# A change to a kernel

A Trainium2 kernel in raw Bass. Each change is traced through the code before it is run; then its result is given, and at the end why.

## The inputs

From the reference program:

~~~python
D_MODEL = 1024
BATCH = 1
SEQ = 1024
DEPTH = 1
DEC_BATCH = 8
DEC_SEQ = 8
PAST_LEN = 8192
PAGE_SIZE = 128
D_PLE = 256
A_HEADS = 8
A_HEAD_DIM = 64
A_WIDTH = A_HEADS * A_HEAD_DIM
DECAY_LORA = 64
AAA_LORA = 64
GATE_LORA = 128
GN_EPS_RWKV = 64e-5
B_HEADS = 4
B_QK_DIM = 64
B_V_DIM = 128
B_QK_WIDTH = B_HEADS * B_QK_DIM
B_WIDTH = B_HEADS * B_V_DIM
RET_CHUNK = 128
ROPE_BASE = 10000.0
GN_EPS = 1e-5
MIX_WIDTH = A_WIDTH + B_WIDTH
SHIFT_WIDTH = 3 * A_WIDTH + DECAY_LORA + AAA_LORA + GATE_LORA
IN_WIDTH = SHIFT_WIDTH + 2 * B_QK_WIDTH + 2 * B_WIDTH
N_GROUPS = 4
EXPERTS_PER_GROUP = 4
N_EXPERTS = N_GROUPS * EXPERTS_PER_GROUP
D_EXPERT = 256
TOP_K_INNER = 2
DEEPNORM_ALPHA = (2 * DEPTH) ** 0.25
DEEPNORM_BETA = (8 * DEPTH) ** -0.25
LN_EPS = 1e-5
kernel_name = "hybrid_rwkv7_retention_hmoe_step"
~~~

The reference program's inputs, by name, type and shape:

~~~text
x_prompt: float32 [1, 1024, 1024]
x_sample: float32 [8, 8, 1024]
p_prompt: float32 [1, 1, 1024, 256]
p_sample: float32 [1, 8, 8, 256]
state_wkv: float32 [1, 8, 8, 64, 64]
state_shift: float32 [1, 8, 1024]
state_ret: float32 [1, 8, 4, 64, 128]
w_in: float32 [1, 1024, 3328]
mu_shift: float32 [1, 1792]
w_decay_up: float32 [1, 64, 512]
decay_base: float32 [1, 512]
w_aaa_up: float32 [1, 64, 512]
aaa_base: float32 [1, 512]
w_gate_up: float32 [1, 128, 512]
k_k: float32 [1, 512]
k_a: float32 [1, 512]
r_k: float32 [1, 8, 64]
lnx_g: float32 [1, 8, 64]
lnx_b: float32 [1, 8, 64]
ret_gn_g: float32 [1, 4, 128]
ret_gn_b: float32 [1, 4, 128]
w_out: float32 [1, 1024, 1024]
ln1_g: float32 [1, 1024]
ln1_b: float32 [1, 1024]
router_coarse_w: float32 [1, 1024, 4]
router_coarse_b: float32 [1, 4]
router_fine_w: float32 [1, 1024, 16]
router_fine_b: float32 [1, 16]
expert_w1: float32 [1, 16, 1024, 256]
expert_w3: float32 [1, 16, 1024, 256]
expert_w2: float32 [1, 16, 256, 1024]
ln2_g: float32 [1, 1024]
ln2_b: float32 [1, 1024]
w_ple: float32 [1, 256, 1024]
w_ple_gate: float32 [1, 1024, 1024]
ple_norm_g: float32 [1, 1024]
~~~

## The kernel

This version passes the check below. Parts that the changes do not touch are left out, as marked.

~~~python
from contextlib import ExitStack
import numpy as np
import concourse.bass as bass
from concourse import mybir
F32 = mybir.dt.float32
F16 = mybir.dt.float16
U32 = mybir.dt.uint32
I32 = mybir.dt.int32
ALU = mybir.AluOpType
ACT = mybir.ActivationFunctionType
AX = mybir.AxisListType.X
P = 128
D = 1024
KD = D // P
SEQ = 1024
DB, DS = 8, 8
PAST = 8192
D_PLE = 256
HA, NA = 8, 64
WA = HA * NA
HB, NK, NV = 4, 64, 128
# ... lines 22 to 30 left out
NT = SEQ // P
TILES = NT + 1
TS = DB * DS
ROWS = TILES * P
SAMPLE0 = 1 + SEQ
LEVELS = 7
LEVELS_S = 3
MASKED = 5
# ... lines 39 to 44 left out
MC_GRAM, MC_D, MC_M0, MC_LVL, MC_CDEC, MC_BLK, MC_N = 0, 512, 1024, 1152, 1152 + 7 * 128, 1152 + 7 * 128 + 2, 1152 + 7 * 128 + 10
# ... lines 46 to 53 left out
def shape_constants():
# ... lines 55 to 80 left out
    mc = np.zeros((2, P, MC_N), np.float32)
# ... lines 82 to 113 left out
    def __init__(self, nc, ctx, name, per, by=1, primed=False):
        self.sem = ctx.enter_context(nc.semaphore(name)) if ctx is not None else nc.alloc_semaphore(name)
        self.per, self.by, self.primed = per, by, primed
# ... lines 117 to 119 left out
    def at(self, t, j=None):
        return (t * self.per + (self.per if j is None else j) + (1 if self.primed else 0)) * self.by
def split_hi(act, hi, x, scale):
    return act.activation(hi, x, ACT.Copy, scale=scale)
def split_lo(dve, lo, x, scale, hi):
    return dve.scalar_tensor_tensor(lo, x, scale, hi, ALU.mult, ALU.subtract)
def project(nc, soft, x_all, w_mixed, w_plain, mu, proj, sorted_h, load_next):
    nb = 6
    per = 2 * TILES
# ... lines 129 to 132 left out
    with ExitStack() as ctx:
        def sb(name, shape, dt=F32):
            return ctx.enter_context(nc.sbuf_tensor("pj_" + name, shape, dt))
        def sem(name):
            return ctx.enter_context(nc.semaphore("pj_" + name))
# ... lines 138 to 143 left out
        bank = [ctx.enter_context(nc.psum_tensor(f"pj_ps{b}", [P, 512], F32)) for b in range(nb)]
# ... lines 145 to 161 left out
        with nc.Block() as block:
            @block.sync
            def _(sp):
# ... lines 165 to 173 left out
                def store(i, q, mixed):
                    b = q % nb
                    rows = proj[P * (q % TILES):P * (q % TILES) + P]
# ... lines 177 to 199 left out
            def _(pe):
                def two_slices(i, mixed):
                    width, s0 = wide[mixed], 0 if mixed else MIXED
                    for q in range(per):
# ... lines 204 to 213 left out
                        for k in range(KD):
                            if m == 0 and k % kp == 0:
                                pe.wait_ge(w_lo, (s0 + 2 * i + u) * pieces + k // kp + 1)
                            for n, (x, y) in enumerate(((xh, wh_m), (xh, wl_m), (xl, wh_m))):
                                mm = nc.tensor.matmul(bank[b][:, 0:width], x[:, m, k], packed(y, u, mixed)[:, k], start=(k == 0 and n == 0), stop=(k == KD - 1 and n == 2))
# ... lines 219 to 296 left out
class MixerConstants:
    def __init__(self, nc, ctx):
        def sb(name, shape):
            return ctx.enter_context(nc.sbuf_tensor("mx_" + name, shape, F32))
# ... lines 301 to 303 left out
        self.mc, self.mcs = sb("mc", [P, MC_N]), sb("mcs", [P, MC_N])
        self.ident = sb("ident", [P, P])
# ... lines 306 to 312 left out
def mixer(nc, const, proj, fconst, s0T_d, r0_d, yT_d, wkv_p, ret_p, wkv_s, ret_s):
    signals = []
    with ExitStack() as ctx:
        def sb(name, shape):
            return ctx.enter_context(nc.sbuf_tensor("mx_" + name, shape, F32))
        def two(name, shape):
            return [sb(f"{name}{u}", shape) for u in range(2)]
        def sig(name, per, by=1, primed=False):
            signals.append(Signal(nc, None, "mx_" + name, per, by, primed))
            return signals[-1]
        vec, wlo, wga, mc, mcs, ident = const.vec, const.wlo, const.wga, const.mc, const.mcs, const.ident
        halves = sb("halves", [P, 8])
        one = sb("one", [P, 1])
# ... lines 326 to 342 left out
        em = two("em", [P, HA // 2, DB])
# ... lines 344 to 349 left out
        arT = sb("arT", [P, HA // 2, 2, P])
        bT = sb("bT", [P, HA // 2, P])
        kT = sb("kT", [P, HA // 2, P])
        qT = sb("qT", [P, 4, P])
        kTr = sb("kTr", [P, 2, P])
        G = sb("G", [P, HA, 4, P])
        scT = sb("scT", [P, HB, P])
        ET_all, M_all, MT_all, X_all = (sb(n, [P, HA, P]) for n in ("ET", "M", "MT", "X"))
        ET, M, MT, X = ([z[:, 4 * g:4 * g + 4] for g in range(2)] for z in (ET_all, M_all, MT_all, X_all))
        X6 = X[1].rearrange("p a (c d) -> p (a c) d", d=64)
        wsb = sb("wsb", [P, HA, NA])
        usb = sb("usb", [P, HA, NA])
        S = sb("S", [P, HA // 2, NA])
        S0 = sb("S0", [P, HA // 2, 2, NA])
# ... lines 364 to 375 left out
        r0 = sb("r0", [P, DB, 2, NV])
        wTs = sb("wTs", [64, 2, 4, 2, TS])
        oTs = sb("oTs", [P, 2, 2, TS])
        B = [ctx.enter_context(nc.psum_tensor(f"mx_ps{b}", [P, 512], F32)) for b in range(8)]
# ... lines 380 to 397 left out
        gram_d = sig("gram_d", HA)
        sc_d = sig("sc_d", 2)
        s0_d = sig("s0_d", 2)
        m0_d = sig("m0_d", 4)
        m_d = sig("m_d", 2 * MASKED)
        mt_d = sig("mt_d", 2 * MASKED + 1)
        state_d = sig("state_d", 7, primed=True)
        ya_d = sig("ya_d", 11, primed=True)
        yb_d = sig("yb_d", 9)
        lora_a = sig("lora_a", 2)
        loraT_a = sig("loraT_a", 1)
        tz_a = sig("tz_a", 2)
        gate_a = sig("gate_a", 1)
# ... lines 411 to 416 stand in the diff
        sil_a = sig("sil_a", 1)
        sq_a = sig("sq_a", 2)
        yT_a = sig("yT_a", 2, primed=True)
        rn_g = sig("rn_g", 1)
        mt0_g = sig("mt0_g", 4)
        et_g = sig("et_g", 2 * MASKED)
        rs_g = sig("rs_g", 2)
        sil1_g = sig("sil1_g", 1)
        sil_g = sig("sil_g", 1)
        loraT_p = sig("loraT_p", 1)
# ... lines 427 to 432 stand in the diff
        x_p = sig("x_p", 2 * MASKED + 1)
        m_p = sig("m_p", 2 * MASKED)
# ... lines 435 to 447 left out
        sw_p = sig("sw_p", 1)
        sw_a = sig("sw_a", 4)
# ... lines 450 to 460 left out
        def later(t, n):
            return not isinstance(t, int) or t >= n
        @block.sync
        def _(sp):
            def load(t, u, k, sample=False):
                if later(t, 2):
                    sp.wait_ge(ya_d.sem, ya_d.at(t - 2, 4))
                    sp.nop(nofuse=True)
                sp.wait_ge(mix_d.sem, mix_d.at(t, 0))
                if sample:
                    rows = proj[SAMPLE0:SAMPLE0 + DB * (DS + 1)].rearrange("(b t) c -> b t c", b=DB)
                    sp.dma_start(sh[u][0:TS, :], rows[:, 1:, 0:SHIFT_W]).then_inc(rwkv_in[u].sem, 16)
                    sp.dma_start(past[0:TS, :], rows[:, :DS, IN_W:]).then_inc(rwkv_in[u].sem, 16)
                    sp.dma_start(curB[u][0:TS, :], rows[:, 1:, SHIFT_W:IN_W]).then_inc(ret_in[u].sem, 16)
# ... lines 475 to 480 left out
            def store(t):
                sp.wait_ge(yT_a.sem, yT_a.at(t))
# ... lines 483 to 486 left out
            sp.dma_start(r0[:], r0_d).then_inc(s0T_in.sem, 16)
# ... lines 488 to 495 left out
            sp.wait_ge(state_d.sem, state_d.at(NT - 1))
            sp.dma_start(wkv_p, S[:]).then_inc(st_out.sem, 16)
# ... lines 498 to 501 left out
            sp.dma_start(ret_s, r0[:]).then_inc(st_out.sem, 16)
# ... lines 503 to 508 left out
        def _(pe):
            mm = nc.tensor.matmul
# ... lines 511 to 516 stand in the diff
                nc.tensor.transpose(B[0][:, P:2 * P], sh[u][:, 3 * WA + P:3 * WA + 2 * P], ident[:]).then_inc(loraT_p.sem, 1)
            def f_z(t, u):
                pe.wait_ge(loraT_a.sem, loraT_a.at(t))
                mm(B[1][:], loraT[0:64, 0:P], wlo[0:64, :], start=True, stop=True).then_inc(z_p.sem, 1)
                mm(B[0][:], loraT[64:128, 0:P], wlo[64:128, :], start=True, stop=True).then_inc(z_p.sem, 1)
                pe.wait_ge(z_d.sem, z_d.at(t, 1))
                mm(B[1][:], loraT[:, P:2 * P], wga[:], start=True, stop=True).then_inc(z_p.sem, 1)
            def f_cum(t, u):
                pe.wait_ge(lwa_d.sem, lwa_d.at(t, 1))
                mm(B[0][:], fc[u][:, FC_TI:FC_TI + P], lw[:], start=True, stop=True).then_inc(cum_p.sem, 1)
                pe.wait_ge(gate_a.sem, gate_a.at(t))
                mm(B[1][:], fc[u][:, FC_TE:FC_TE + P], lw[:], start=True, stop=True).then_inc(cum_p.sem, 1)
                pe.wait_ge(exp_a.sem, exp_a.at(t, 2))
                for q in range(HA // 2):
                    m = mm(B[0][:, q * DB:(q + 1) * DB], lw[:, q * P:(q + 1) * P], fc[u][:, FC_SEL:FC_SEL + DB], start=True, stop=True)
                m.then_inc(cum_p.sem, 1)
            def turn(t, u):
                srcs = [(e2, scaled_d, 4), (bt[u], scaled_d, 1), (e1, scaled_d, 3), (kt[u], scaled_d, 2)]
                for n, (src, s, j) in enumerate(srcs):
                    pe.wait_ge(s.sem, s.at(t, j))
                    if n >= 2:
                        pe.wait_ge(turn_a.sem, turn_a.at(t, n - 1))
# ... lines 539 to 544 stand in the diff
                    src = rot[:, q * P:(q + 1) * P] if q < 2 else qh[:, (q - 2) * P:(q - 1) * P]
                    m = nc.tensor.transpose(B[2][:, q * P:(q + 1) * P], src, ident[:])
                m.then_inc(turn_p.sem, 1)
                pe.wait_ge(turn_a.sem, turn_a.at(t, 4))
# ... lines 549 to 602 stand in the diff
                        for h in range(4):
                            m = mm(B[4 + g][:, h * P:(h + 1) * P], MT[g][:, h], X[g][:, h], start=True, stop=True)
                        m.then_inc(m_p.sem, 1)
# ... lines 606 to 611 stand in the diff
                pe.wait_ge(m_d.sem, m_d.at(t, n))
                nc.tensor.nop(nofuse=True)
                for h in range(HA):
                    m = mm(B[2][hi, 64 * h:64 * h + 64], G[lo, h, 0, hi], M_all[lo, h, lo], start=True, stop=True)
                m.then_inc(x_p.sem, 1)
                pe.wait_ge(mt_d.sem, mt_d.at(t, n))
                pe.wait_ge(x_a.sem, x_a.at(t, n + 1))
                nc.tensor.nop(nofuse=True)
                for h in range(HA):
                    m = mm(B[6][lo, 64 * h:64 * h + 64], X6[hi, h], MT_all[hi, h, hi], start=True, stop=True)
                m.then_inc(mt_p.sem, 1)
            def chunk(t, u, i, sample, last):
                n = TS if sample else P
                vA, vB = sh[u], curB[u]
                pe.wait_ge(mt_d.sem, mt_d.at(t, 2 * last if sample else None))
                if not sample:
                    pe.wait_ge(state_d.sem, state_d.at(t, 0))
# ... lines 629 to 637 left out
                if not sample:
# ... lines 639 to 642 left out
                    pe.wait_ge(s0_d.sem, s0_d.at(t))
                pe.wait_ge(x_a.sem, x_a.at(t, 2 * last if sample else None))
                for h in range(HA):
                    q, r = h // 2, slice(64 * (h % 2), 64 * (h % 2) + 64)
                    o = B[2][0:n, h * NA:(h + 1) * NA]
                    if sample:
                        mm(o, wTs[0:64, h % 2, q, 0], ident[0:64, 0:64], start=True, stop=False)
                    elif h % 2 == 0:
                        mm(B[2][:, h * NA:(h + 2) * NA], arT[:, q, 0], S0[:, q], start=True, stop=False)
                    m = mm(o, G[0:n, h, 2, 0:n], vA[0:n, 2 * WA + h * NA:2 * WA + (h + 1) * NA], start=False, stop=sample or h % 2 == 1)
                m.then_inc(w_p.sem, 1)
                if later(t, 1):
                    turn_y(t - 1, 0)
                pe.wait_ge(w_a.sem, w_a.at(t))
                for h in range(HA):
                    m = mm(B[3][0:n, h * NA:(h + 1) * NA], MT[h // 4][0:n, h % 4, 0:n], wsb[0:n, h], start=True, stop=True)
                m.then_inc(u_p.sem, 1)
                if later(t, 1):
                    turn_y(t - 1, 1)
                if sample:
                    token_sums(vblk_d, vnew_p, kt[u], rv_spread, (0, 1))
                pe.wait_ge(u_a.sem, u_a.at(t))
                pe.wait_ge(m_d.sem, m_d.at(t, 2 * last - 2 if sample else None))
                if not sample:
                    for q in range(HA // 2):
                        cols, val = slice(q * P, (q + 1) * P), slice(2 * WA + q * P, 2 * WA + (q + 1) * P)
                        mm(B[5][:, cols], bt[u][:, cols], usb[:, 2 * q:2 * q + 2], start=True, stop=False)
                        m = mm(B[5][:, cols], kt[u][:, cols], vA[:, val], start=False, stop=True)
                    m.then_inc(ds_p.sem, 1)
                for h in range(HA):
                    q, r = h // 2, slice(64 * (h % 2), 64 * (h % 2) + 64)
                    o = B[4][0:n, h * NA:(h + 1) * NA]
                    if sample:
                        mm(o, wTs[0:64, h % 2, q, 1], ident[0:64, 0:64], start=True, stop=False)
                    elif h % 2 == 0:
                        mm(B[4][:, h * NA:(h + 2) * NA], arT[:, q, 1], S0[:, q], start=True, stop=False)
                    mm(o, G[0:n, h, 1, 0:n], usb[0:n, h], start=False, stop=False)
                    m = mm(o, G[0:n, h, 3, 0:n], vA[0:n, 2 * WA + h * NA:2 * WA + (h + 1) * NA], start=False, stop=sample or h % 2 == 1)
# ... lines 681 to 707 stand in the diff
                        pe.wait_ge(rnew_d.sem, 2 * n + q - 1)
                    for o in range(2):
                        h = 2 * q + o
                        m = mm(B[q][64 * o:64 * o + 64, :], kh[0][0:TS, h * NK:(h + 1) * NK], rv_spread[4 * n + h], start=True, stop=True)
# ... lines 712 to 721 left out
            def turn_y(t, n):
                s, b = ((yb_d, 1), (ya_d, 0))[n]
                if n == 0:
                    pe.wait_ge(exp_a.sem, exp_a.at(NT if later(t, NT - 1) and isinstance(t, int) else t + 2))
                pe.wait_ge(s.sem, s.at(t))
                pe.wait_ge(yT_a.sem, yT_a.at(t, 0))
                for q in range(4):
                    src = y[:, 8 * b + 2 * q:8 * b + 2 * q + 2].rearrange("p h d -> p (h d)")
                    m = nc.tensor.transpose(B[b][:, q * P:(q + 1) * P], src, ident[:])
                m.then_inc(yT_p.sem, 1)
            def start():
                const.wait(pe)
                pe.wait_ge(ret_in[0].sem, 32)
                f_loraT(0, 0)
                f_z(0, 0)
# ... lines 737 to 743 stand in the diff
                f_loraT(t + 1, 1 - u)
                level(t, 4)
                f_z(t + 1, 1 - u)
                level(t, 5)
                level6(t)
                pe.wait_ge(ret_in[1 - u].sem, (i + 1 + u) * 32)
                f_cum(t + 1, 1 - u)
# ... lines 751 to 760 stand in the diff
                token_sums(vblk_d, vnew_p, kt[0], rv_spread, (2, 3))
                token_sums(ublk_d, unew_p, bt[0], u_spread, range(4), vsum_d)
# ... lines 763 to 766 left out
        def _(act):
            fn = nc.scalar.activation
            cp = nc.scalar.copy
# ... lines 770 to 777 left out
            def f_loraT(t):
                act.wait_ge(loraT_p.sem, loraT_p.at(t))
                cp(loraT[:], B[0][:, 0:2 * P]).then_inc(loraT_a.sem, 1)
# ... lines 781 to 785 left out
            def f_gate(t, u):
                act.wait_ge(z_p.sem, z_p.at(t, 3))
                if later(t, 2):
                    act.wait_ge(ya_d.sem, ya_d.at(t - 2))
                cp(gate[u][:], B[1][:]).then_inc(gate_a.sem, 1)
            def f_exp(t, u):
                act.wait_ge(cum_p.sem, cum_p.at(t, 1))
                fn(e1[:], B[0][:], ACT.Exp).then_inc(exp_a.sem, 1)
                act.wait_ge(kk_d.sem, kk_d.at(t, 2))
                fn(e3[:], B[0][:], ACT.Exp, scale=-1.0).then_inc(exp_a.sem, 1)
                act.wait_ge(cum_p.sem, cum_p.at(t, 2))
                fn(e2[:], B[1][:], ACT.Exp).then_inc(exp_a.sem, 1)
                act.wait_ge(cum_p.sem, cum_p.at(t, 3))
                fn(em[u][:], B[0][:, 0:HA // 2 * DB].rearrange("p (q b) -> p q b", b=DB), ACT.Exp).then_inc(exp_a.sem, 1)
            def turn(t):
                outs = [(arT[:, :, 0], 2, 512), (bT[:], 3, 512), (arT[:, :, 1], 2, 512), (kT[:], 3, 512), (qT[:], 2, 512), (kTr[:], 3, 256)]
# ... lines 802 to 807 stand in the diff
                    act.wait_ge(x_p.sem, x_p.at(t, n))
                    if j > 1:
                        act.wait_ge(mt_p.sem, mt_p.at(t, n - 2))
                    cp(X[g][:], B[2 + g][:].rearrange("p (h t) -> p h t", t=P)).then_inc(x_a.sem, 1)
            def level6(t):
# ... lines 813 to 826 stand in the diff
                fn(sg[:], curB[u][:, 1024:1536], ACT.Tanh, scale=0.5).then_inc(sil_a.sem, 1)
            def tail(t, u, n, sample):
                if not sample:
                    silu_in(t, u)
                act.wait_ge(w_p.sem, w_p.at(t))
                cp(wsb[0:n], B[2][0:n].rearrange("p (h d) -> p h d", h=HA)).then_inc(w_a.sem, 1)
                if sample:
# ... lines 834 to 837 left out
                cp(usb[0:n], B[3][0:n].rearrange("p (h d) -> p h d", h=HA)).then_inc(u_a.sem, 1)
                if later(t, 1):
                    turn_y(t - 1, 1)
                act.wait_ge(yb_d.sem, yb_d.at(t, 3))
                fn(sq[:], y[:, 8:16].rearrange("p h d -> p (h d)"), ACT.Square).then_inc(sq_a.sem, 1)
            def square_a(t):
                act.wait_ge(ya_d.sem, ya_d.at(t, 3))
                fn(t2[:], y[:, 0:8].rearrange("p h d -> p (h d)"), ACT.Square).then_inc(sq_a.sem, 1)
            def turn_y(t, n):
# ... lines 847 to 849 left out
                cp(yT[:, 4 - 4 * n:8 - 4 * n], B[1 - n][:].rearrange("p (k t) -> p k t", t=P)).then_inc(yT_a.sem, 1)
# ... lines 851 to 858 left out
            def body(t, u, i):
# ... lines 860 to 868 left out
                level(t, 4)
                f_z(t + 1, 1 - u)
                level(t, 5)
                f_gate(t + 1, 1 - u)
                level6(t)
                f_exp(t + 1, 1 - u)
# ... lines 875 to 883 stand in the diff
                square_a(NT)
                turn_y(NT, 0)
# ... lines 886 to 888 left out
        def _(dve):
# ... lines 890 to 916 left out
            def f_kk2(t, u):
                dve.wait_ge(rn_g.sem, rn_g.at(t))
                tt(heads(kk[:], HA), heads(kk[:], HA), over(rn[:], NA), ALU.mult).then_inc(kk_d.sem, 1)
# ... lines 920 to 922 left out
                if later(t, 2):
                    dve.wait_ge(ya_d.sem, ya_d.at(t - 2))
# ... lines 925 to 927 left out
            def f_scale(t, u):
                dve.wait_ge(exp_a.sem, exp_a.at(t, 2))
# ... lines 930 to 933 left out
                dve.wait_ge(exp_a.sem, exp_a.at(t, 3))
# ... lines 935 to 941 left out
            def f_rot(t, u, k):
# ... lines 943 to 946 left out
                sin = fc[u][:, FC_SIN:FC_SIN + 32].unsqueeze(1).broadcast_to([P, 16, 32])
# ... lines 948 to 952 left out
                tt(r4[:, :, 0], a4[:, :, 0], b4[:, :, 1], ALU.subtract).then_inc(rot_d.sem, 1)
                tt(r4[:, :, 1], b4[:, :, 0], a4[:, :, 1], ALU.add).then_inc(rot_d.sem, 1)
# ... lines 955 to 989 stand in the diff
                        tt(x, half(B[4 + g][:], 0), x, ALU.add).then_inc(m_d.sem, 1)
                    dve.wait_ge(mt_p.sem, mt_p.at(t, n))
                    x = half(MT[g].rearrange("p h t -> p (h t)"), 1)
                    tt(x, half(B[6 + g][:], 1), x, ALU.add).then_inc(mt_d.sem, 1)
            def level6(t):
                lo, hi = slice(0, 64), slice(64, P)
                dve.wait_ge(mt_p.sem, mt_p.at(t, 2 * MASKED + 1))
                nc.vector.tensor_copy(MT_all[lo, :, hi], B[6][lo].rearrange("p (h d) -> p h d", d=64)).then_inc(mt_d.sem, 1)
# ... lines 998 to 1016 left out
            def moments_a(t, u, sample):
                moments(ya_d, t, 0, HA, NA, (y_p, B[4]), yA)
                dve.wait_ge(sil_g.sem, sil_g.at(t))
                dve.wait_ge(bonus_d.sem, bonus_d.at(t if sample else t + 1))
                tt(heads(t1[:], HA), heads(sh[u][:, 2 * WA:3 * WA], HA), over(bonus[u][:], NA), ALU.mult).then_inc(ya_d.sem, 1)
            def tail(t, u, c):
                moments_b(t)
                dve.wait_ge(dr_p.sem, dr_p.at(t))
                for h in range(HB):
                    q, r = h // 2, slice(64 * (h % 2), 64 * (h % 2) + 64)
                    stt(R[r, q, h % 2], R[r, q, h % 2], c[r, MC_CDEC + q:MC_CDEC + q + 1], B[7][r, q * NV:(q + 1) * NV], ALU.mult, ALU.add).then_inc(state_d.sem, 1)
# ... lines 1028 to 1086 left out
            def v_sum(pairs):
                for j in pairs:
                    dve.wait_ge(vnew_p.sem, j + 1)
                    tt(s0T[:, :, j], B[(5, 7, 2, 3)[j]][:].rearrange("p (b d) -> p b d", b=DB), s0T[:, :, j], ALU.add).then_inc(vsum_d.sem, 1)
            def u_spreads():
                dve.wait_ge(u_a.sem, u_a.at(NT))
                dve.wait_ge(x_p.sem, x_p.at(NT, 2 * (LEVELS_S - 1)))
                dve.wait_ge(mt_p.sem, mt_p.at(NT, 2 * (LEVELS_S - 1)))
                head_spread(u_spread, lambda h: usb[0:TS, h], ublk_d)
            def u_sum(pairs):
                for j in pairs:
                    dve.wait_ge(unew_p.sem, j + 1)
                    st = s0T[:, :, j]
                    tt(st, B[(5, 7, 2, 3)[j]][:].rearrange("p (b d) -> p b d", b=DB), st, ALU.add).then_inc(usum_d.sem, 1)
                    dve.wait_ge(usum_d.sem, j + 1)
                    tt(st, st, over(em[0][:, j], NA), ALU.mult).then_inc(unew_d.sem, 1)
            def start():
                nc.vector.memset(S[:], 0.0).then_inc(s_zero.sem, 1)
                nc.vector.memset(R[:], 0.0).then_inc(s_zero.sem, 1)
                nc.vector.memset(S0[:], 0.0).then_inc(s_zero.sem, 1)
                dve.wait_ge(s_zero.sem, 3)
                state_d.prime(dve)
                ya_d.prime(dve)
# ... lines 1110 to 1114 left out
                f_lwa(0)
                f_kk2(0, 0)
# ... lines 1117 to 1138 stand in the diff
                f_rot(t + 1, 1 - u, i + u)
                f_scale(t + 1, 1 - u)
# ... lines 1141 to 1153 stand in the diff
                v_sum((0, 1))
                norms1b(NT)
# ... lines 1156 to 1165 left out
        def _(pool):
            tt = nc.gpsimd.tensor_tensor
            def f_rn(t):
                pool.wait_ge(kk_d.sem, kk_d.at(t, 3))
                tt(rn[:], ss[:], halves[:, 0:HA], ALU.pow).then_inc(rn_g.sem, 1)
            def mask_e(t, g, j, c):
                m = c[:, MC_LVL + j * P:MC_LVL + (j + 1) * P].unsqueeze(1).broadcast_to([P, 4, P])
                tt(ET[g][:], G[:, 4 * g:4 * g + 4, 0], m, ALU.mult).then_inc(et_g.sem, 1)
# ... lines 1174 to 1180 stand in the diff
                    tt(MT[g][:], MT[g][:], ident[:].unsqueeze(1).broadcast_to([P, 4, P]), ALU.add).then_inc(mt0_g.sem, 1)
            def level(t, j, c):
                for g in range(2):
                    pool.wait_ge(x_p.sem, x_p.at(t, 2 * (j - 2) + g + 1))
                    mask_e(t, g, j, c)
            def tail(t, u):
                pool.wait_ge(sil_a.sem, sil_a.at(t))
                tt(sg[:], sg[:], one[:].broadcast_to([P, WA]), ALU.add).then_inc(sil1_g.sem, 1)
                pool.wait_ge(sil1_g.sem, sil1_g.at(t))
                tt(sg[:], sg[:], curB[u][:, 1024:1536], ALU.mult).then_inc(sil_g.sem, 1)
            def norms(t):
                pool.wait_ge(yb_d.sem, yb_d.at(t, 5))
                tt(rs[:, HA:], var[:, HA:], halves[:, 0:HB], ALU.pow).then_inc(rs_g.sem, 1)
                pool.wait_ge(ya_d.sem, ya_d.at(t, 6))
# ... lines 1195 to 1233 left out
def merge(nc, soft, x_rows, shift_p, shift_s, yT_d, w_out, w_router, vec2, ident_d, ident, halves, h_rows, h_dram, logits):
    pieces = 4
    kp = KD // pieces
    with ExitStack() as ctx:
        def sb(name, shape):
            return ctx.enter_context(nc.sbuf_tensor("mg_" + name, shape, F32))
        def half_precision(name, shape):
            return ctx.enter_context(nc.sbuf_tensor("mg_" + name, shape, F16))
        def two(name, shape):
            return [sb(f"{name}{u}", shape) for u in range(2)]
        def sig(name, per, by=1, primed=False):
            return Signal(nc, ctx, "mg_" + name, per, by, primed)
# ... lines 1246 to 1252 left out
        B = [ctx.enter_context(nc.psum_tensor(f"mg_ps{b}", [P, 512], F32)) for b in range(8)]
# ... lines 1254 to 1266 left out
        turn_a = sig("turn_a", 2, primed=True)
        router_p = sig("router_p", 1, primed=True)
        logit_d = sig("logit_d", 1, primed=True)
        with nc.Block() as block:
# ... lines 1271 to 1282 left out
            def _(sp):
# ... lines 1284 to 1290 left out
                last = x_rows[SAMPLE0:SAMPLE0 + DB * (DS + 1)].rearrange("(b t) c -> b t c", b=DB)[:, DS]
# ... lines 1292 to 1410 left out
def route(nc, soft, weights, logits, h_rows, rconst, slot_u, weight, tile_expert, sorted_h):
    n = TILES
    with ExitStack() as ctx:
        def sb(name, shape, dt=F32):
            return ctx.enter_context(nc.sbuf_tensor("rt_" + name, shape, dt))
# ... lines 1416 to 1421 left out
        O = sb("O", [P, n, NE])
# ... lines 1423 to 1434 left out
        exp_a = Signal(nc, ctx, "rt_exp_a", 1)
# ... lines 1436 to 1441 left out
        with nc.Block() as block:
# ... lines 1443 to 1454 left out
            def _(pe):
                pe.wait_ge(step.sem, O_READY)
                rows = O[:].rearrange("p n e -> p (n e)")
# ... lines 1458 to 1460 left out
            def _(pool):
                pool.wait_ge(slots_d.sem, 1)
                for t in range(n):
                    rows = P if t < NT else TS
# ... lines 1465 to 1540 left out
class ExpertWeights:
    ahead = 4
    early = 2
    def __init__(self, nc, ctx, w13_d, w2_d):
        def ring(name, shape):
            return [ctx.enter_context(nc.sbuf_tensor(f"ex_{name}{u}", shape, F32)) for u in range(self.ahead)]
# ... lines 1547 to 1557 left out
def experts(nc, weights, ident, tile_expert, sorted_h, sorted_y, const, w_ple, w_pgate, vec3):
# ... lines 1559 to 1563 left out
    with ExitStack() as ctx:
        def ring(n, name, shape):
            return [ctx.enter_context(nc.sbuf_tensor(f"ex_{name}{u}", shape, F32)) for u in range(n)]
        def sig(name, per, by=1, primed=False):
            return Signal(nc, ctx, "ex_" + name, per, by, primed)
# ... lines 1569 to 1571 left out
        B = [ctx.enter_context(nc.psum_tensor(f"ex_ps{b}", [P, 512], F32)) for b in range(7)]
# ... lines 1573 to 1575 left out
        turn_a = sig("turn_a", 2)
# ... lines 1577 to 1584 left out
        with nc.Block() as block:
# ... lines 1586 to 1629 left out
            def _(pe):
                mm = nc.tensor.matmul
# ... lines 1632 to 1735 left out
        self.hi = Signal(nc, ctx, "fi_w_hi", 1)
        self.lo = Signal(nc, ctx, "fi_w_lo", 1, primed=True)
# ... lines 1738 to 1763 left out
def finish(nc, soft, const, ident, halves, h_dram, slot_u, weight, sorted_y, pT_d, out_d):
    with ExitStack() as ctx:
        def sb(name, shape, dt=F32):
            return ctx.enter_context(nc.sbuf_tensor("fi_" + name, shape, dt))
        def two(name, shape, dt=F32):
            return [sb(f"{name}{u}", shape, dt) for u in range(2)]
        def sig(name, per, by=1, primed=False):
            return Signal(nc, ctx, "fi_" + name, per, by, primed)
# ... lines 1772 to 1791 left out
        turn_a, turn_d = sig("turn_a", 2), sig("turn_d", 2)
# ... lines 1793 to 1799 left out
        with nc.Block() as block:
# ... lines 1801 to 1807 left out
            def first(t):
                return isinstance(t, int) and t == 0
# ... lines 1810 to 1840 left out
            def _(pool):
                def gather(t, u):
                    rows = TS if t == NT else P
# ... lines 1844 to 1971 left out
def program(nc, a, o):
    proj = nc.dram_tensor("proj", (ROWS, PROJ_W), F32, kind="Internal").ap()
# ... lines 1974 to 1976 left out
    with ExitStack() as soft:
# ... lines 1978 to 1983 left out
        with ExitStack() as ctx:
# ... lines 1985 to 1987 left out
            ident = ctx.enter_context(nc.sbuf_tensor("ident", [P, P], F32))
# ... lines 1989 to 1998 left out
def layout(inputs):
    z = {n: np.asarray(a) for n, a in inputs.items()}
    out = {}
    rows = np.zeros((ROWS, D), np.float32)
# ... lines 2003 to 2052 left out
~~~

## The check

Each version is built for the chip and then run in the instruction-level simulator with its race detector on. The run must end, and the outputs must be finite and agree with the reference within bounds. A version can fail by a data race, a semaphore race, a deadlock, NaN or inf, wrong values, a read of memory that it has not written, or a refusal by the build. The simulator fills memory that was never written with NaN and refuses most reads of bytes that still belong to an earlier tile.

## Change 1, to the kernel above

~~~diff
--- before.py
+++ after.py
@@ -411,6 +411,7 @@
         kksq_a = sig("kksq_a", 1)
         exp_a = sig("exp_a", 4)
         turn_a = sig("turn_a", 6)
+        l_a = sig("l_a", 2)
         x_a = sig("x_a", 2 * MASKED + 1)
         w_a = sig("w_a", 1)
         u_a = sig("u_a", 1)
@@ -427,6 +428,7 @@
         z_p = sig("z_p", 3)
         cum_p = sig("cum_p", 3)
         turn_p = sig("turn_p", 6)
+        l_p = sig("l_p", 1)
         gram_p = sig("gram_p", HA)
         sc_p = sig("sc_p", 1)
         l0_p = sig("l0_p", 2)
@@ -511,6 +513,8 @@
             def f_loraT(t, u):
                 pe.wait_ge(lora_d.sem, lora_d.at(t))
                 pe.wait_ge(exp_a.sem, exp_a.at(t, 0))
+                if later(t, 1):
+                    pe.wait_ge(sc_d.sem, sc_d.at(t - 1))
                 if later(t, 2):
                     pe.wait_ge(yT_a.sem, yT_a.at(t - 3))
                 nc.tensor.transpose(B[0][:, 0:P], sh[u][:, 3 * WA:3 * WA + P], ident[:])
@@ -539,6 +543,16 @@
                     for q in range(4):
                         m = nc.tensor.transpose(B[2 + n % 2][:, q * P:(q + 1) * P], src[:, q * P:(q + 1) * P], ident[:])
                     m.then_inc(turn_p.sem, 1)
+                    if n == 1:
+                        lower(t)
+                if later(t, 1):
+                    pe.wait_ge(yb_d.sem, yb_d.at(t - 1, 3))
+                    pe.wait_ge(state_d.sem, state_d.at(t - 1, 4))
+                for g in range(2):
+                    pe.wait_ge(l_a.sem, l_a.at(t, g + 1))
+                    for h in range(4):
+                        m = nc.tensor.transpose(B[6 + g][:, h * P:(h + 1) * P], G[:, 4 * g + h, 0], ident[:])
+                    m.then_inc(l0_p.sem, 1)
                 pe.wait_ge(rot_d.sem, rot_d.at(t))
                 pe.wait_ge(turn_a.sem, turn_a.at(t, 3))
                 for q in range(4):
@@ -549,54 +563,54 @@
                 for q in range(2):
                     m = nc.tensor.transpose(B[3][:, q * P:(q + 1) * P], rot[:, (q + 2) * P:(q + 3) * P], ident[:])
                 m.then_inc(turn_p.sem, 1)
-            def grams(t):
-                pe.wait_ge(turn_a.sem, turn_a.at(t, 4))
-                pe.wait_ge(state_d.sem, state_d.at(t, 0))
-                if later(t, 1):
-                    pe.wait_ge(yb_d.sem, yb_d.at(t - 1, 3))
-                    pe.wait_ge(ya_d.sem, ya_d.at(t - 1, 3))
-                def turn_l(g):
-                    pe.wait_ge(gram_d.sem, gram_d.at(t, 4 * g + 4))
-                    if g == 0:
-                        pe.wait_ge(turn_a.sem, turn_a.at(t, 5))
-                    else:
-                        pe.wait_ge(turn_a.sem, turn_a.at(t, 6))
-                    for h in range(4):
-                        m = nc.tensor.transpose(B[2 + g][:, h * P:(h + 1) * P], G[:, 4 * g + h, 0], ident[:])
-                    m.then_inc(l0_p.sem, 1)
-                for h in range(HA):
+            def lower(t):
+                pe.wait_ge(turn_a.sem, turn_a.at(t, 2))
+                pe.wait_ge(exp_a.sem, exp_a.at(t))
+                if later(t, 2):
+                    pe.wait_ge(yT_a.sem, yT_a.at(t - 2))
+                for h in (0, 5, 2, 7, 4, 1, 6, 3):
                     q, r = h // 2, slice(64 * (h % 2), 64 * (h % 2) + 64)
-                    if h >= 2:
-                        pe.wait_ge(gram_d.sem, gram_d.at(t, h - 1))
-                    mm(B[4 + h % 2][:, 0:2 * P], bT[r, q], arT[r, q], start=True, stop=True)
-                    mm(B[4 + h % 2][:, 2 * P:], kT[r, q], arT[r, q], start=True, stop=True).then_inc(gram_p.sem, 1)
-                    if h == 5:
-                        turn_l(0)
+                    m = mm(B[h // 4][:, h % 4 * P:(h % 4 + 1) * P], bT[r, q], arT[r, q, 0], start=True, stop=True)
+                m.then_inc(l_p.sem, 1)
+            def grams(t, q):
+                if q == 0:
+                    pe.wait_ge(turn_a.sem, turn_a.at(t, 4))
+                    pe.wait_ge(l_a.sem, l_a.at(t))
+                else:
+                    pe.wait_ge(gram_d.sem, gram_d.at(t, 2 * q))
+                rows = (slice(0, 64), slice(64, P))
+                for o, r in enumerate(rows):
+                    mm(B[o][:, 0:P], bT[r, q], arT[r, q, 1], start=True, stop=True)
+                for o, r in enumerate(rows):
+                    mm(B[o][:, P:3 * P], kT[r, q], arT[r, q], start=True, stop=True).then_inc(gram_p.sem, 1)
+            def scores(t):
                 pe.wait_ge(turn_a.sem, turn_a.at(t, 6))
-                if isinstance(t, int) and t == NT:
-                    pe.wait_ge(sw_a.sem, 4)
-                for h in (0, 2, 1, 3):
+                pe.wait_ge(gram_d.sem, gram_d.at(t))
+                for h in range(HB):
                     q, r = h // 2, slice(64 * (h % 2), 64 * (h % 2) + 64)
-                    m = mm(B[6 + h % 2][:, q * P:(q + 1) * P], kTr[r, q], qT[r, q], start=True, stop=True)
+                    m = mm(B[h % 2][:, q * P:(q + 1) * P], kTr[r, q], qT[r, q], start=True, stop=True)
                 m.then_inc(sc_p.sem, 1)
-                turn_l(1)
             def level(t, j, last=LEVELS - 1):
                 n = 2 * (j - 1)
                 for g in range(2):
                     pe.wait_ge(et_g.sem, et_g.at(t, n + g + 1))
                     if j == 1:
                         pe.wait_ge(m0_d.sem, m0_d.at(t, 2 * g + 2))
+                        pe.wait_ge(turn_a.sem, turn_a.at(t, 6))
                     else:
                         pe.wait_ge(m_d.sem, m_d.at(t, n - 2 + g + 1))
                     for h in range(4):
                         m = mm(B[2 + g][:, h * P:(h + 1) * P], ET[g][:, h], M[g][:, h], start=True, stop=True)
                     m.then_inc(x_p.sem, 1)
+                if j == 1:
+                    grams(t, 2)
+                    pe.wait_ge(state_d.sem, state_d.at(t, 0))
+                    if later(t, 1):
+                        pe.wait_ge(ya_d.sem, ya_d.at(t - 1, 3))
                 for g in range(2):
                     pe.wait_ge(x_a.sem, x_a.at(t, n + g + 1))
                     if j == 1:
                         pe.wait_ge(mt0_g.sem, mt0_g.at(t, 2 * g + 2))
-                        pe.wait_ge(gram_d.sem, gram_d.at(t))
-                        pe.wait_ge(sc_d.sem, sc_d.at(t))
                     else:
                         pe.wait_ge(mt_d.sem, mt_d.at(t, n - 2 + g + 1))
                     if j < last:
@@ -606,6 +620,10 @@
                     for h in range(4):
                         m = mm(B[6 + g][:, h * P:(h + 1) * P], X[g][:, h], MT[g][:, h], start=True, stop=True)
                     m.then_inc(mt_p.sem, 1)
+                    if j == 1 and g == 0:
+                        grams(t, 3)
+                if j == 1:
+                    scores(t)
             def level6(t):
                 n = 2 * MASKED
                 lo, hi = slice(0, 64), slice(64, P)
@@ -681,27 +699,25 @@
                 m.then_inc(y_p.sem, 1)
             def sample_in():
                 pe.wait_ge(s0T_in.sem, 32)
-                pe.wait_ge(turn_a.sem, turn_a.at(NT, 3))
-                pe.wait_ge(exp_a.sem, exp_a.at(NT))
-                pe.wait_ge(yT_a.sem, yT_a.at(NT - 2))
+                pe.wait_ge(turn_a.sem, turn_a.at(NT, 6))
+                for q in range(2):
+                    for b in range(DB):
+                        for par in range(2):
+                            r = slice(64 * par, 64 * par + 64)
+                            m = mm(B[2 + par][:, q * TS + b * DS:q * TS + (b + 1) * DS], r0[r, b, q], qT[r, 2 + q, b * DS:(b + 1) * DS], start=True, stop=True)
+                m.then_inc(sw_p.sem, 1)
+                pe.wait_ge(state_d.sem, state_d.at(NT, 0))
+                pe.wait_ge(ya_d.sem, ya_d.at(NT - 1, 3))
                 for q in range(4):
                     for b in range(DB):
                         for par in range(2):
                             r = slice(64 * par, 64 * par + 64)
-                            out = B[par][0:64, q * P:(q + 1) * P].rearrange("p (w t) -> p w t", w=2)[:, :, b * DS:(b + 1) * DS]
+                            out = B[4 + par][0:64, q * P:(q + 1) * P].rearrange("p (w t) -> p w t", w=2)[:, :, b * DS:(b + 1) * DS]
                             m = mm(out, s0T[r, b, q], arT[r, q, :, b * DS:(b + 1) * DS], start=True, stop=True)
                 m.then_inc(sw_p.sem, 1)
-                pe.wait_ge(turn_a.sem, turn_a.at(NT, 5))
-                pe.wait_ge(yb_d.sem, yb_d.at(NT - 1, 3))
-                pe.wait_ge(state_d.sem, state_d.at(NT, 0))
-                for q in range(2):
-                    for b in range(DB):
-                        for par in range(2):
-                            r = slice(64 * par, 64 * par + 64)
-                            m = mm(B[6 + par][:, q * TS + b * DS:q * TS + (b + 1) * DS], r0[r, b, q], qT[r, 2 + q, b * DS:(b + 1) * DS], start=True, stop=True)
-                m.then_inc(sw_p.sem, 1)
+                pe.wait_ge(sw_a.sem, 4)
             def ret_sums(n):
-                pe.wait_ge(sw_a.sem, 2)
+                pe.wait_ge(sc_d.sem, sc_d.at(NT))
                 for q in range(2):
                     pe.wait_ge(rblk_d.sem, 2 * n + q + 1)
                     if n > 0:
@@ -737,7 +753,8 @@
                 f_cum(0, 0)
             def body(t, u, i):
                 turn(t, u)
-                grams(t)
+                grams(t, 0)
+                grams(t, 1)
                 level(t, 1)
                 level(t, 2)
                 level(t, 3)
@@ -751,10 +768,11 @@
                 chunk(t, u, i, False, LEVELS - 1)
             def end():
                 turn(NT, 0)
+                grams(NT, 0)
+                grams(NT, 1)
                 sample_in()
-                grams(NT)
+                level(NT, 1, LEVELS_S - 1)
                 ret_sums(0)
-                level(NT, 1, LEVELS_S - 1)
                 ret_sums(1)
                 level(NT, 2, LEVELS_S - 1)
                 chunk(NT, 0, NT // 2, True, LEVELS_S - 1)
@@ -802,6 +820,10 @@
                 for n, (out, b, w) in enumerate(outs):
                     act.wait_ge(turn_p.sem, turn_p.at(t, n + 1))
                     cp(out, B[b][:, 0:w].rearrange("p (q t) -> p q t", t=P)).then_inc(turn_a.sem, 1)
+                    if n == 1:
+                        act.wait_ge(l_p.sem, l_p.at(t))
+                        for g in range(2):
+                            cp(G[:, 4 * g:4 * g + 4, 0], B[g][:].rearrange("p (h t) -> p h t", t=P)).then_inc(l_a.sem, 1)
             def level(t, j):
                 for g in range(2):
                     n = 2 * (j - 1) + g + 1
@@ -813,14 +835,14 @@
                 act.wait_ge(x_p.sem, x_p.at(t, 2 * MASKED + 1))
                 act.wait_ge(mt_p.sem, mt_p.at(t, 2 * MASKED))
                 cp(X6[64:P], B[2][64:P].rearrange("p (h d) -> p h d", d=64)).then_inc(x_a.sem, 1)
-            def sample_w():
+            def sample_o():
                 act.wait_ge(sw_p.sem, 1)
                 for par in range(2):
-                    cp(wTs[:, par], B[par][0:64, :].rearrange("p (q w t) -> p q w t", q=4, w=2)).then_inc(sw_a.sem, 1)
-            def sample_o():
+                    cp(oTs[:, par], B[2 + par][:, 0:2 * TS].rearrange("p (q t) -> p q t", q=2)).then_inc(sw_a.sem, 1)
+            def sample_w():
                 act.wait_ge(sw_p.sem, 2)
                 for par in range(2):
-                    cp(oTs[:, par], B[6 + par][:, 0:2 * TS].rearrange("p (q t) -> p q t", q=2)).then_inc(sw_a.sem, 1)
+                    cp(wTs[:, par], B[4 + par][0:64, :].rearrange("p (q w t) -> p q w t", q=4, w=2)).then_inc(sw_a.sem, 1)
             def silu_in(t, u):
                 if later(t, 1):
                     act.wait_ge(yb_d.sem, yb_d.at(t - 1))
@@ -875,9 +897,9 @@
                 tail(t, u, P, False)
             def end():
                 turn(NT)
+                sample_o()
+                square_a(NT - 1)
                 sample_w()
-                square_a(NT - 1)
-                sample_o()
                 level(NT, 1)
                 level(NT, 2)
                 tail(NT, 0, TS, True)
@@ -955,35 +977,36 @@
                 dve.wait_ge(rot_d.sem, rot_d.at(t, 4))
                 for out, c0, col in ((qh, 0, FC_CROSS), (kh[u], 256, FC_KDEC)):
                     tt(heads(out[:], HB), heads(rot[:, c0:c0 + 256], HB), over(fc[u][:, col:col + HB], NK), ALU.mult).then_inc(rot_d.sem, 1)
-            def grams(t, u, c, sample):
-                def first(g):
+            def lowers(t, c):
+                m0 = c[:, MC_M0:MC_M0 + P].unsqueeze(1).broadcast_to([P, 4, P])
+                for g in range(2):
                     dve.wait_ge(l0_p.sem, l0_p.at(t, g + 1))
-                    m0 = c[:, MC_M0:MC_M0 + P].unsqueeze(1).broadcast_to([P, 4, P])
-                    tt(M[g][:], B[2 + g][:].rearrange("p (h t) -> p h t", t=P), m0, ALU.mult).then_inc(m0_d.sem, 1)
+                    tt(M[g][:], B[6 + g][:].rearrange("p (h t) -> p h t", t=P), m0, ALU.mult).then_inc(m0_d.sem, 1)
                     dve.wait_ge(m0_d.sem, m0_d.at(t, 2 * g + 1))
                     tt(M[g][:], M[g][:], ident[:].unsqueeze(1).broadcast_to([P, 4, P]), ALU.add).then_inc(m0_d.sem, 1)
-                for h in range(HA):
+            def grams(t, q, c):
+                for h in (2 * q, 2 * q + 1):
                     dve.wait_ge(gram_p.sem, gram_p.at(t, h + 1))
-                    tt(G[:, h].rearrange("p a b -> p (a b)"), B[4 + h % 2][:], c[:, MC_GRAM:MC_GRAM + 512], ALU.mult).then_inc(gram_d.sem, 1)
-                    if h == 6:
-                        first(0)
+                    tt(G[:, h, 1:4].rearrange("p a b -> p (a b)"), B[h % 2][:, 0:3 * P], c[:, MC_GRAM + P:MC_GRAM + 4 * P], ALU.mult).then_inc(gram_d.sem, 1)
+            def scores(t, c):
                 dve.wait_ge(sc_p.sem, sc_p.at(t))
                 for o in range(2):
                     dmask = c[:, MC_D + 256 * o:MC_D + 256 * o + 256].rearrange("p (h t) -> p h t", h=2)
-                    tt(scT[:, o::2], B[6 + o][:, 0:256].rearrange("p (h t) -> p h t", h=2), dmask, ALU.mult).then_inc(sc_d.sem, 1)
-                first(1)
-                if not sample:
-                    dve.wait_ge(exp_a.sem, exp_a.at(t))
-                    dve.wait_ge(state_d.sem, state_d.at(t, 0))
-                    for o in range(2):
-                        r = slice(64 * o, 64 * o + 64)
-                        decay = em[u][r, :, 0].unsqueeze(2).broadcast_to([64, 4, NA])
-                        tt(S0[r, :, o], S[r], decay, ALU.mult).then_inc(s0_d.sem, 1)
-            def level(t, j, last=LEVELS - 1):
+                    tt(scT[:, o::2], B[o][:, 0:256].rearrange("p (h t) -> p h t", h=2), dmask, ALU.mult).then_inc(sc_d.sem, 1)
+            def decayed_state(t, u):
+                dve.wait_ge(exp_a.sem, exp_a.at(t))
+                dve.wait_ge(state_d.sem, state_d.at(t, 0))
+                for o in range(2):
+                    r = slice(64 * o, 64 * o + 64)
+                    decay = em[u][r, :, 0].unsqueeze(2).broadcast_to([64, 4, NA])
+                    tt(S0[r, :, o], S[r], decay, ALU.mult).then_inc(s0_d.sem, 1)
+            def level(t, j, c, last=LEVELS - 1):
                 def half(x, side):
                     return x.rearrange("p (n two b) -> p n two b", two=2, b=1 << j)[:, :, side]
                 for g in range(2):
                     n = 2 * (j - 1) + g + 1
+                    if j == 1:
+                        grams(t, 2 + g, c)
                     if j < last:
                         dve.wait_ge(m_p.sem, m_p.at(t, n))
                         x = half(M[g].rearrange("p h t -> p (h t)"), 0)
@@ -1117,22 +1140,26 @@
                 f_rot(0, 0, 0)
                 f_scale(0, 0)
             def body(t, u, i):
-                grams(t, u, mc, False)
+                lowers(t, mc)
+                grams(t, 0, mc)
+                grams(t, 1, mc)
+                level(t, 1, mc)
+                scores(t, mc)
+                decayed_state(t, u)
                 if later(t, 1):
                     norms1(t - 1)
-                level(t, 1)
-                level(t, 2)
+                level(t, 2, mc)
                 f_mix(t + 1, 1 - u, i + u)
-                level(t, 3)
+                level(t, 3, mc)
                 f_lora(t + 1, 1 - u)
                 f_kk1(t + 1, 1 - u)
                 if later(t, 1):
                     norms2(t - 1)
-                level(t, 4)
+                level(t, 4, mc)
                 f_z(t + 1)
                 if later(t, 1):
                     norms3(t - 1, 1 - u)
-                level(t, 5)
+                level(t, 5, mc)
                 f_lwa(t + 1)
                 f_kk2(t + 1, 1 - u)
                 level6(t)
@@ -1141,13 +1168,16 @@
                 tail(t, u, mc)
             def end():
                 ret_spread()
-                grams(NT, 0, mcs, True)
+                lowers(NT, mcs)
+                grams(NT, 0, mcs)
+                grams(NT, 1, mcs)
+                level(NT, 1, mcs, LEVELS_S - 1)
+                scores(NT, mcs)
                 ret_new(0)
                 norms1(NT - 1)
-                level(NT, 1, LEVELS_S - 1)
                 ret_new(1)
                 norms2(NT - 1)
-                level(NT, 2, LEVELS_S - 1)
+                level(NT, 2, mcs, LEVELS_S - 1)
                 norms3(NT - 1, 1)
                 v_spread()
                 moments_b(NT)
@@ -1174,7 +1204,7 @@
             def first(t, c):
                 m0 = c[:, MC_LVL:MC_LVL + P].unsqueeze(1).broadcast_to([P, 4, P])
                 for g in range(2):
-                    pool.wait_ge(gram_d.sem, gram_d.at(t, 4 * g + 4))
+                    pool.wait_ge(l_a.sem, l_a.at(t, g + 1))
                     mask_e(t, g, 1, c)
                     tt(MT[g][:], G[:, 4 * g:4 * g + 4, 0], m0, ALU.mult).then_inc(mt0_g.sem, 1)
                     pool.wait_ge(mt0_g.sem, mt0_g.at(t, 2 * g + 1))
~~~

### Trace

1. Hunks in order.
- Signals: new `l_a` (per 2) and `l_p` (per 1), neither primed.
- PE `f_loraT`: new wait on `sc_d(t-1)` before writing B[0].
- PE `turn`: calls `lower(t)` at n==1; transposes of `G[:,h,0]` go to B[6], B[7].
- PE `grams` is split into `lower` (B[0], B[1]), `grams(t,q)` (B[0], B[1]) and `scores` (B[0], B[1]); `level` j==1 interleaves them.
- PE `sample_in`: o part in B[2], B[3], w part in B[4], B[5], then waits `sw_a>=4`; `ret_sums` waits `sc_d(NT)`.
- PE `body` and `end` reordered.
- ACT `turn` copies B[g] to `G[:,4g:4g+4,0]`; `sample_o` and `sample_w` swapped.
- DVE: `lowers`, `grams(t,q)`, `scores`, `decayed_state`; new order.
- Pool `first` waits `l_a` instead of `gram_d`.

2. `lower`: do the row tiles share a bank? Head h uses rows `64*(h%2)` and bank `h//4`. Order (0,5,2,7,4,1,6,3) gives:
- h0: rows 0-63, B0. h5: rows 64-127, B1. h2: rows 0-63, B0. h7: rows 64-127, B1.
- h4: rows 0-63, B1. h1: rows 64-127, B0. h6: rows 0-63, B1. h3: rows 64-127, B0.
All outputs cover 128 partitions, so every quadrant is written.

3. h7 (row tile 64) writes B1 columns 384-511, and the very next instruction, h4 (row tile 0), writes B1 columns 0-127. No wait and no increment stands between them; the only `then_inc(l_p.sem, 1)` is on h3. B0 likewise receives row tile 0 (h0, h2) and then row tile 64 (h1, h3) unguarded. The Trainium skill, "PSUM — Partial Sum Buffer", states that different row tiles may not access one bank at the same time, that software must synchronise them, and that such writes raise the collision error. The Trainium skill, "TensorE: Matmul & The Clock Gate", states that matmuls on different row groups run concurrently, starting about 4 ns apart; in-order start and end does not mean the earlier has finished. The old code kept `B[4 + h % 2]` and `B[6 + h % 2]`, one bank per row tile. Here h7 and h4 overlap in B1: a bank conflict, first met in `turn(0, 0)`, on every tile.

4. Earlier readers of B0/B1 before `lower(t)`. `exp_a.at(t)` = 4t+4 covers all four `f_exp` reads. `turn_y(t-2, ·)` writes B0/B1 in `chunk(t-1)`; primed `yT_a.at(t-2)` = 2(t-2)+3 covers both ACT copies. DVE's `scores(t-1)` reads are covered by `sc_d(t-1)` in `f_loraT(t)`. Those three waits close it.

5. Overwriting `G[:,·,0]` from ACT. Last earlier readers on each engine: Pool `mask_e` up to level 5 (PE waited on `et_g` then), and PE `level6(t-1)`, which completes before the later transposes whose `turn_p` ACT waits for, matmuls finishing in order. Ordered. `bT` and `arT[:,:,0]` are written at turn_a 2 and 1, and `lower` waits for 2.

6. Deadlock in `turn`? t=0: PE n=0,1 give turn_p 1,2; ACT copies give turn_a 1,2; PE `lower` gives l_p 1; ACT gives l_a 1,2. PE n=2 waits turn_a 1, n=3 waits turn_a 2, then l_a 1,2, and gives l0_p 1,2. PE waits turn_a 3, 4, which ACT supplies after turn_p 3, 4. For t≥1, `yb_d(t-1,3)` and `state_d(t-1,4)` = 7(t-1)+5 come from DVE `tail(t-1)`, which up to these two counts needs only `chunk(t-1)`. Primed count 1 plus four `stt` reads of B[7] meets it. Whether B[6]'s other readers fall under `yb_d(t-1,3)` lies in lines left out.

7. Grams and level 1, counted. `grams(t,0)` waits l_a 2t+2, so ACT's reads of B0/B1 are finished. gram_p rises 2 per q, 8 per tile, matching HA. `grams(t,1)` waits gram_d 8t+2, q=2 waits +4, q=3 waits +6, `scores` waits +8. Each bank B[o] gets only row tile o here. DVE order: lowers, grams 0, 1, grams 2, m_p 1, mt_p 1, grams 3, m_p 2, mt_p 2, scores. PE issues grams 2 before m_p 1, grams 3 after mt_p 1, scores last: each DVE wait is met by an earlier PE instruction. No cycle. B[6+g] is overwritten after `m0_d(2g+2)`; B[2+g] after turn_a 6; B[4], B[5] after `state_d(t,0)` and `ya_d(t-1,3)`.

8. Layout of G. Old bank: bT·a, bT·r, kT·a, kT·r at slots 0-3. New columns 0:128 hold bT·r, 128:384 hold kT·a and kT·r, multiplied by mask columns 128:512 into slots 1-3. These match. Slot 0 is now unmasked; its readers apply `MC_M0`, `MC_LVL` masks, or take block `[lo, hi]` in `level6`. Whether the level masks lie inside the gram mask is set in lines left out. One PSUM input per DVE op, fp32 ACT copy from PSUM: both legal.

9. Removed waits: `sc_d(t)` and `gram_d(t)` in level 1 guarded B[4]-B[7], no longer used by those stages. `scT` is read in `chunk(t)` after `f_loraT(t+1)` waited on `sc_d(t)`; in `end`, `ret_sums` waits `sc_d(NT)`, which also frees B0/B1.

10. Sample path. o matmuls wait turn_a 6 (qT written, B2/B3 drained); par selects both row tile and bank. sw_p 1 releases `sample_o`, sw_p 2 releases `sample_w`, and `sw_a>=4` holds `level(NT,1)` off B2-B5. `square_a(NT-1)` needs `ya_d(NT-1,3)` from DVE's earlier tail. DVE `ret_new(0)` follows `scores(NT)`, as PE's `ret_sums(0)` follows its `scores`. Consistent on the printed lines.

11. Weighing. Counts and waits close, and no deadlock is traced. The one fault shown by printed lines is step 3: two row tiles writing B1 back to back, and B0 soon after, with no semaphore, on the first tile and every schedule. The deliberate order suggests a check that might accept pairs an instruction apart, but h7 and h4 are adjacent. The unmasked slot 0 is only a possible, later value issue. The forecast is a PSUM bank conflict.

Verdict before the run: it fails with a data race (chance of passing: 35 in 100).

### Result

The version failed with a data race.

~~~text
PsumBankConflict: PSUM bank conflict (core 0): PE WRITE(mx_ps1) and the earlier PE WRITE(mx_ps1) both use PSUM bank 1, partitions 0-31, and nothing orders them: the earlier instruction is PE instruction #1751 and engine PE is only synchronized with PE instructions through #1747. PSUM collision: two Tensor Engine matmuls from different row tiles (stationary operands at SBUF partitions 64 and 0, tiling mode 64x128) write the same PSUM bank quadrant (partitions 0-127 and 0-127) without ordering. The PE array runs different row tiles of one tiling mode concurrently; on trn2 this is NRT error 1004 (PSUM_COLLISION) at 4 or more fp32 columns per matmul and silently wrong sums at 1-2 columns.
Prior Instruction I-2747 :  PE Matmult out=[dt.float32@mx_ps1_set+384:[[512, 128], [1, 128]]] in=[dt.float32@mx_arT_set+66304:[[1024, 64], [1, 128]], dt.float32@mx_bT_set+33152:[[512, 64], [1, 128]]] start_tensor_calc=True stop_tensor_calc=True tile_size=(64, 128) tile_position=(64, 0) 
Current Instruction I-2748 :  PE Matmult out=[dt.float32@mx_ps1_set:[[512, 128], [1, 128]]] in=[dt.float32@mx_arT_set+512:[[1024, 64], [1, 128]], dt.float32@mx_bT_set+256:[[512, 64], [1, 128]]] start_tensor_calc=True stop_tensor_calc=True tile_size=(64, 128) tile_position=(0, 0) 
~~~

## Trying a fix

Step 3 found this: I-2747 (row tile 64, `mx_ps1` column 384) is h7, I-2748 (row tile 0, column 0) is h4. Banks must go by `h % 2`. ACT's copies then fill alternate heads, so both group readers must wait for both.

~~~diff
--- before.py
+++ after.py
@@ -550,5 +550,5 @@
                     pe.wait_ge(state_d.sem, state_d.at(t - 1, 4))
                 for g in range(2):
-                    pe.wait_ge(l_a.sem, l_a.at(t, g + 1))
+                    pe.wait_ge(l_a.sem, l_a.at(t))
                     for h in range(4):
                         m = nc.tensor.transpose(B[6 + g][:, h * P:(h + 1) * P], G[:, 4 * g + h, 0], ident[:])
@@ -569,7 +569,7 @@
                 if later(t, 2):
                     pe.wait_ge(yT_a.sem, yT_a.at(t - 2))
-                for h in (0, 5, 2, 7, 4, 1, 6, 3):
+                for h in range(HA):
                     q, r = h // 2, slice(64 * (h % 2), 64 * (h % 2) + 64)
-                    m = mm(B[h // 4][:, h % 4 * P:(h % 4 + 1) * P], bT[r, q], arT[r, q, 0], start=True, stop=True)
+                    m = mm(B[h % 2][:, q * P:(q + 1) * P], bT[r, q], arT[r, q, 0], start=True, stop=True)
                 m.then_inc(l_p.sem, 1)
             def grams(t, q):
@@ -824,5 +824,5 @@
                         act.wait_ge(l_p.sem, l_p.at(t))
                         for g in range(2):
-                            cp(G[:, 4 * g:4 * g + 4, 0], B[g][:].rearrange("p (h t) -> p h t", t=P)).then_inc(l_a.sem, 1)
+                            cp(G[:, g::2, 0], B[g][:].rearrange("p (h t) -> p h t", t=P)).then_inc(l_a.sem, 1)
             def level(t, j):
                 for g in range(2):
@@ -1205,5 +1205,5 @@
                 m0 = c[:, MC_LVL:MC_LVL + P].unsqueeze(1).broadcast_to([P, 4, P])
                 for g in range(2):
-                    pool.wait_ge(l_a.sem, l_a.at(t, g + 1))
+                    pool.wait_ge(l_a.sem, l_a.at(t))
                     mask_e(t, g, 1, c)
                     tt(MT[g][:], G[:, 4 * g:4 * g + 4, 0], m0, ALU.mult).then_inc(mt0_g.sem, 1)
~~~

B[0] now takes only row tile 0 and B[1] only row tile 64, as in `grams` and `scores`. Head h = 2q + o lands in column block q of B[o], which `G[:, g::2, 0]` reads in that order. Counts stay at eight matmuls, one `l_p` and two `l_a`; both copies come before any wait on them, so no cycle appears. The remaining risk is the unmasked slot 0 or a left-out reader of B[6]. A pass is more likely than not. Chance of passing: 82 in 100.

The patched version passed the check.

The pass confirms that splitting `lower`'s banks by `h % 2`, with alternate heads copied, cures the fault in the simulator; the patched version was not run on a chip. The changed loop order and the two `l_a` waits were not tested alone. Each group now waits for both copies, which it needs, so group 0 gives up starting after the first. "B[0] now takes only row tile 0 and B[1] only row tile 64" holds for `lower`, `grams` and `scores`, not for the whole kernel: `f_z` has `mm(B[0][:], loraT[64:128, 0:P]`.

## Why change 1 failed

The deciding rule is in the Trainium skill, "PSUM — Partial Sum Buffer": matmuls of different row tiles may not write one bank quadrant at once, and software must order them. Before the change, `B[4 + h % 2]` in `grams` tied bank and row tile to the same bit of h. A chip would be harmed (not run): at 128 fp32 columns, both the message and that page give error 1004.

The trace in hindsight. Step 3 decided it and holds: it named the pair that the message reports.

The message does not print the tile; that the pair is first met in `turn(0, 0)` follows from the code. Step 11's doubt about pairs an instruction apart is answered by the message's test, which is whether anything orders the two writes, not how far apart they stand. The copy into slot 0 of steps 8 and 11 is still unmasked in the patched version, which agrees with the reference in the simulator. Step 6 (B[6]'s readers, and `tail` needing "only `chunk(t-1)`") and step 8 (mask contents) rested on left-out lines.

To carry over. When matmuls that use only part of the array's rows are moved to new PSUM banks, list row tile, bank and output quadrants for each matmul in issue order. Within such a run, matmuls of one tiling mode must give each bank quadrant one row tile only, or a wait or an explicit drain must separate the two; reordering the loop does not order them.
